# A change to a kernel

A Trainium2 kernel in Tile. Each change is traced through the code before it is run; then its result is given, and at the end why.

## The inputs

From the reference program:

~~~python
D_MODEL = 1024
BATCH = 1
SEQ = 512
DEPTH = 2
GRID_W = 64
CTX_LEN = 256
N_MIXERS = 3
EPS = 1e-6
N_HEADS = 16
N_KV_HEADS = 4
HEAD_DIM = D_MODEL // N_HEADS
Q_PER_KV = N_HEADS // N_KV_HEADS
QKV_DIM = (N_HEADS + 2 * N_KV_HEADS) * HEAD_DIM
ROPE_THETA = 10000.0
Q_BLOCK = 128
POOL_WINDOWS = (2, 4, 8, 16)
POOL_GROUP = D_MODEL // len(POOL_WINDOWS)
SSM_D_INNER = 2 * D_MODEL
SSM_HEAD_DIM = 64
SSM_HEADS = SSM_D_INNER // SSM_HEAD_DIM
SSM_GROUPS = 4
SSM_HPG = SSM_HEADS // SSM_GROUPS
SSM_STATE = 128
SSM_CONV = 4
SSM_CHUNK = 128
SSM_GN = SSM_GROUPS * SSM_STATE
SSM_CONV_DIM = SSM_D_INNER + 2 * SSM_GN
SSM_IN_DIM = SSM_D_INNER + SSM_CONV_DIM + 2 * SSM_HEADS
DT_MIN = 0.001
DT_MAX = 0.1
MOE_GROUPS = 4
MOE_EXPERTS_PER_GROUP = 8
MOE_EXPERTS = MOE_GROUPS * MOE_EXPERTS_PER_GROUP
MOE_TOPK = 2
MOE_HIDDEN = 512
MOE_BLOCK = 256
N_ATTN_LAYERS = (DEPTH + 2) // N_MIXERS
N_POOL_LAYERS = (DEPTH + 1) // N_MIXERS
N_SSM_LAYERS = DEPTH // N_MIXERS
~~~

The reference program's inputs, by name, type and shape:

~~~text
x: float32 [1, 512, 1024]
c: float32 [1, 1024]
ctx: float32 [1, 256, 1024]
c_ctx: float32 [1024]
w_ada: float32 [2, 1024, 6144]
b_ada: float32 [2, 6144]
norm_mix_g: float32 [2, 1024]
norm_ffn_g: float32 [2, 1024]
final_norm_g: float32 [1024]
attn_w_qkv: float32 [1, 1024, 1536]
attn_w_o: float32 [1, 1024, 1024]
attn_q_norm_g: float32 [1, 64]
attn_k_norm_g: float32 [1, 64]
pool_w: float32 [1, 4, 256, 256]
pool_scale: float32 [1, 1024]
ssm_w_in: float32 [0, 1024, 5184]
ssm_conv_w: float32 [0, 4, 3072]
ssm_conv_b: float32 [0, 3072]
ssm_dt_bias: float32 [0, 2, 32]
ssm_a_log: float32 [0, 2, 32]
ssm_d: float32 [0, 2, 32]
ssm_norm_g: float32 [0, 2048]
ssm_w_out: float32 [0, 2048, 1024]
moe_w_router_group: float32 [2, 1024, 4]
moe_w_router_expert: float32 [2, 1024, 32]
moe_w_gate_up: float32 [2, 32, 1024, 1024]
moe_w_down: float32 [2, 32, 512, 1024]
~~~

## The kernel

This version passes the check below. Parts that the changes do not touch are left out, as marked.

~~~python
from collections import deque
from contextlib import ExitStack
import numpy as np
import concourse.bass as bass
import concourse.tile as tile
from concourse import bacc, mybir
from concourse.bass import ds
from concourse.bass_utils import run_bass_kernel_spmd
F32 = mybir.dt.float32
F32R = mybir.dt.float32r
BF16 = mybir.dt.bfloat16
I32 = mybir.dt.int32
# ... lines 13 to 16 left out
D = 1024
KD = D // 128
SEQ = 512
NT = SEQ // 128
# ... lines 21 to 23 left out
HD = 64
# ... lines 25 to 47 left out
_C = {}
_off = 0
for _n, _w in (("ident", 128), ("iota", SEQ), ("tcol", NT), ("w8", EPG), ("w4", NG),
               ("edge", 4 * 16), ("tri", 128), ("cos", NT * HD), ("sin", NT * HD)):
    _C[_n] = (_off, _off + _w)
    _off += _w
NCONST = _off
def make_consts():
    c = np.zeros((128, NCONST), np.float32)
    def put(n, v):
        a, b = _C[n]
        c[:, a:b] = v
    p = np.arange(128)
    put("ident", np.eye(128))
    put("tri", p[:, None] < p[None, :])
# ... lines 63 to 69 left out
    nf = HD // 4
# ... lines 71 to 74 left out
    cs = np.repeat(np.cos(ang), 2, axis=1).reshape(NT, 128, HD).transpose(1, 0, 2)
    sn = np.sin(ang)
    sn = np.stack([-sn, sn], axis=-1).reshape(NT, 128, HD).transpose(1, 0, 2)
    put("cos", cs.reshape(128, -1))
    put("sin", sn.reshape(128, -1))
    return c
class Stream:
# ... lines 82 to 86 left out
    def add(self, src, shape, key=None):
        self.todo.append((src, shape, key))
    def fill(self, limit=None):
        if limit is not None:
            self.limit = limit
        while self.todo and self.out < self.limit:
            src, shape, key = self.todo.popleft()
            t = self.pool.tile(shape, F32, tag="s8", name="wt")
            for z, part in enumerate(src if isinstance(src, list) else [src]):
                self.nc.sync.dma_start(t[:, z] if isinstance(src, list) else t, part)
            self.ready.append((key, t))
            self.out += 1
    def get(self, *key):
        while True:
            for n, (k, t) in enumerate(self.ready):
                if not key or k == key:
                    del self.ready[n]
                    return t
            self.fill(max(self.limit, self.out + 1))
    def done(self, n=1):
        self.out -= n
        self.fill()
def bcast_rows(ap, n):
    return bass.AP(tensor=ap.tensor, offset=ap.offset, ap=[[0, 128], [1, n]])
# ... lines 111 to 116 left out
class Banks:
    def __init__(self, pool, bufs, names=None):
        self.pool, self.bufs, self.names = pool, bufs, names or {}
    def tile(self, shape, dt, tag=None, name=None, bufs=None):
        tag = self.names.get(tag, tag)
        return self.pool.tile(shape, dt, tag=tag, name=name, bufs=self.bufs[tag])
class Fixed:
    def __init__(self, banks):
        self.tiles = {t: [banks.tile([128, 512], F32, tag=t, name="f" + t) for _ in range(n)] for t, n in banks.bufs.items()}
        self.n = dict.fromkeys(self.tiles, 0)
    def tile(self, shape, dt, tag=None, name=None, bufs=None):
        self.n[tag] += 1
        return self.tiles[tag][self.n[tag] % len(self.tiles[tag])]
class Kernel:
    def __init__(self, tc, a, out, stop=None):
        self.tc, self.nc, self.a, self.out, self.stop = tc, tc.nc, a, out, stop
    def build(self):
        tc, nc, a = self.tc, self.nc, self.a
        with ExitStack() as es:
            self.es = es
            pool = lambda s, name, bufs=1, **k: s.enter_context(tc.tile_pool(name=name, bufs=bufs, **k))
            self.pool = pool
            self.cp = pool(es, "const")
            self.dp = pool(es, "dram", space=bass.MemoryType.DRAM)
            self.sm = pool(es, "small", 2)
# ... lines 142 to 149 left out
            with ExitStack() as sm:
                self.mp = pool(sm, "moe", 1)
                self.pm = Banks(pool(sm, "psmoe", 1, space=PSUM),
                                {"g": 1, "u": 1, "t": 1, "y": 2, "ga": 1, "c": 2}, {"tr": "y", "lg": "ga"})
# ... lines 154 to 166 left out
    def load_x(self):
        self.xt = [self.big([128, 2, D], F32, "x") for _ in range(2)]
# ... lines 169 to 172 left out
    def load_consts(self):
        nc, a, cp = self.nc, self.a, self.cp
        ca = _C["edge"][1]
        self.cst = cp.tile([128, ca], F32, name="cst")
        rows = self.rowsA = cp.tile([96, 128], F32, name="rowsA")
        nc.sync.dma_start(self.cst[:, :128], a["consts"][:, :128])
        for i, n in enumerate(("c", "c_ctx")):
            nc.sync.dma_start(rows[8 * i:8 * i + 8], a[n].rearrange("(k p) -> k p", p=128))
        self.xc = self.big([128, NC_, D], F32, "xc")
# ... lines 182 to 184 left out
        nc.sync.dma_start(rows[48:96], a["b_ada"][0].rearrange("(k p) -> k p", p=128))
        g = lambda n: self.cst[:, _C[n][0]:_C[n][1]]
        self.ident, self.iota = g("ident"), g("iota")
        self.tcol, self.w8, self.w4, self.edge = g("tcol"), g("w8"), g("w4"), g("edge")
        self.tri_b = cp.tile([128, 128], BF16, name="tri_b")
        self.ones_b = cp.tile([128, 128], BF16, name="ones_b")
        nc.vector.memset(self.ones_b, 1.0)
        self.ones = cp.tile([128, 32], F32, name="ones")
        nc.vector.memset(self.ones, 1.0)
        self.cols = cp.tile([128, 144], F32, name="cols")
        self.AB = {}
        self.AB2 = {}
        self.gates = cp.tile([128, 512], F32, name="gates")
        nc.gpsimd.memset(self.gates, 0.0)
    def gate_biases(self, i, queue):
        for h, m in enumerate((2, 5)):
            queue.dma_start(self.gates[64 * h:64 * h + 64].rearrange("(j c) n -> j c n", c=32)[:, 0],
                              self.a["b_ada"][i, m * D:(m + 1) * D].rearrange("(j n) -> j n", j=2))
    def load_late_consts(self):
        n = self.cst.shape[1]
        self.nc.sync.dma_start(self.cst[:, 128:], self.a["consts"][:, 128:n])
    def plan_stream(self):
        a = self.a
        st = self.st = Stream(self.nc, self.s8)
        def ada(i, b, ks=range(KD)):
            for k in ks:
                st.add(a["w_ada"][i][k * 128:(k + 1) * 128, b * 2048:(b + 1) * 2048], [128, 2048], ("ada", i, b, k))
        def qkv(n):
            for h in range(2):
                st.add(a["attn_w_qkv"][h * 512:(h + 1) * 512, n * 512:(n + 1) * 512].rearrange("(k p) n -> p k n", p=128),
                       [128, 4, 512], ("qkv", n, h))
        def ada_half(z):
            for q in range(4):
                rows = a["w_ada"][0][q * 256:(q + 1) * 256, :2048].rearrange("(s p) (m h n) -> s p m h n", s=2, m=2, h=2)
                st.add([rows[s, :, :, z] for s in range(2)], [128, 2, 2, 512], ("ada0", z, q))
# ... lines 220 to 228 stand in the diff
        ada(0, 2)
        ada(1, 0)
        def out(n, h):
            st.add(a["attn_w_o"][:, 4 * h:4 * h + 4, n * 512:(n + 1) * 512], [128, 4, 512], ("out", n, h))
        ada(1, 1, [0])
        out(0, 0)
        ada(1, 1, [1])
        out(0, 1)
        ada(1, 1, [2])
        out(1, 0)
        out(1, 1)
        ada(1, 1, range(3, KD))
        def up(i, p):
            if p in ENDS:
                for k in range(KD):
                    st.add([rows2(a["moe_w_gate_up"][i, e], k // 2)[:, k % 2] for e in (2 * p, 2 * p + 1)], [128, 2, D])
                return
            for q in range(4):
                for e in (2 * p, 2 * p + 1):
                    st.add(rows2(a["moe_w_gate_up"][i, e], q), [128, 2, D])
        def down(i, p):
# ... lines 250 to 253 left out
                               [128, 2, 2, 512])
                return
            for q in range(2):
                for e in (2 * p, 2 * p + 1):
                    st.add(rows2(a["moe_w_down"][i, e], q), [128, 2, D])
        for i in range(2):
            for p in range(NPAIR):
                up(i, p)
                down(i, p)
            if i == 0:
                ada(1, 2)
    def cond_columns(self, ps):
        nc = self.nc
        nc.scalar.activation(self.rowsA[0:16], self.rowsA[0:16], AF.Silu)
        p = ps.tile([128, 512], F32, tag="tr", name="pc")
        nc.tensor.transpose(p[:, :96], self.rowsA, self.ident[:96, :96])
        nc.vector.tensor_copy(self.cols[:, :96], p[:, :96])
        self.cond = self.cp.tile([128, KD, 32], F32, name="cond")
# ... lines 272 to 307 stand in the diff
        self.ada_ib = i, b
        self.ada_ps = ps.tile([128, 512], F32, tag=tag, name="ada_ps")
        self.ada_k = 0
    def ada_part(self):
        nc = self.nc
        k, j = divmod(self.ada_k, 4)
        if j == 0:
            self.ada_w = self.st.get("ada", *self.ada_ib, k)
        nc.tensor.matmul(self.ada_ps[32 * j:32 * j + 32], self.cond[:, k], self.ada_w[:, j * 512:(j + 1) * 512],
                         start=(k == 0), stop=(k == KD - 1), tile_position=(0, 32 * j))
        if j == 3:
            self.st.done()
        self.ada_k += 1
        if self.ada_k == 4 * KD:
            self.ada_rows = self.sm.tile([128, 512], F32, name="ada_rows", bufs=1)
            nc.vector.tensor_copy(self.ada_rows, self.ada_ps)
    def ada_sums(self, i, b, other=()):
# ... lines 325 to 327 left out
        for k in range(KD):
            w = self.st.get("ada", i, b, k)
            for j in range(4):
                q = slice(j * 512, (j + 1) * 512)
                if k in other:
                    nc.scalar.activation(w[:, q] if k else acc[:, q], w[:, q], AF.Copy, scale=self.cond[:, k, 0:1])
                    if k:
                        nc.gpsimd.tensor_tensor(acc[:, q], acc[:, q], w[:, q], op=ALU.add)
                elif k == 0:
                    nc.vector.tensor_scalar(acc[:, q], w[:, q], self.cond[:, k, 0:1], None, op0=ALU.mult)
                else:
                    nc.vector.scalar_tensor_tensor(acc[:, q], w[:, q], self.cond[:, k, 0:1], acc[:, q], op0=ALU.mult, op1=ALU.add)
                if j == 3:
                    self.st.done()
                yield
    def ada_sums2(self, i, b):
# ... lines 344 to 346 left out
        for k in range(KD):
            w = self.st.get("ada", i, b, k)
            u, v = slice(0, ADA_CUT), slice(ADA_CUT, 2048)
            if k:
                nc.vector.scalar_tensor_tensor(acc[:, u], w[:, u], self.cond[:, k, 0:1], acc[:, u], op0=ALU.mult, op1=ALU.add)
                nc.scalar.activation(w[:, v], w[:, v], AF.Copy, scale=self.cond[:, k, 0:1])
                nc.gpsimd.tensor_tensor(acc[:, v], acc[:, v], w[:, v], op=ALU.add)
            else:
                nc.vector.tensor_scalar(acc[:, u], w[:, u], self.cond[:, k, 0:1], None, op0=ALU.mult)
                nc.scalar.activation(acc[:, v], w[:, v], AF.Copy, scale=self.cond[:, k, 0:1])
            self.st.done()
            yield
    def ada_total(self, i, b, no_dve=False):
        nc = self.nc
        p = self.bank("tr")
        acc = self.acc.popleft()
        for j in range(4):
            nc.tensor.matmul(p[32 * j:32 * j + 32], self.ones, acc[:, j * 512:(j + 1) * 512], start=True, stop=True,
                             tile_position=(0, 32 * j))
        rows = self.sm.tile([128, 512], F32, name="ada_rows", bufs=1)
        (nc.scalar.copy if no_dve else nc.vector.tensor_copy)(rows, p)
        return lambda: self.ada_place(i, b, rows, self.ps3, no_dve=no_dve)
    def ada_some(self, n):
        for _ in range(n):
            k = next(self.ada, None)
            if k is None:
                return
            if k == 0:
                self.ada_begin(self.ps, 0, 1)
# ... lines 376 to 379 left out
            if k == 4 * KD:
                self.ada_end(self.ps3)
    def ada_end(self, ps, tag="tr"):
        self.ada_place(*self.ada_ib, self.ada_rows, ps, tag)
    def ada_place(self, i, b, rows, ps, tag="tr", no_dve=False):
        nc = self.nc
        eng = nc.gpsimd if no_dve else nc.vector
        if b:
            q = slice(64 * (b - 1), 64 * b)
            eng.tensor_tensor(self.gates[q], self.gates[q], rows[q], op=ALU.add)
        p = ps.tile([128, 512], F32, tag=tag, name="pa")
        pv = p.rearrange("p (n j c) -> p n j c", n=4, c=32)
        for n in range(4):
            nc.tensor.transpose(p[:, n * 128:(n + 1) * 128], rows[:, n * 128:(n + 1) * 128], self.ident)
        gains = {1: self.cols[:, 16 + 8 * i:24 + 8 * i], 4: self.cols[:, 32 + 8 * i:40 + 8 * i]}
        tv = lambda z: z.rearrange("p (j n) -> p n j", j=2)
        for m in (2 * b, 2 * b + 1):
            if m in (2, 5):
                continue
            t = self.cp.tile([128, KD], F32, name=f"mod{i}{m}")
            j0 = 2 * (m % 2)
            bias = self.cols[:, 48 + 48 * i + 8 * m:56 + 48 * i + 8 * m]
            src = pv[:, :, j0:j0 + 2, 0]
            if no_dve:
                nc.scalar.copy(tv(t), src)
                src = tv(t)
            eng.tensor_tensor(tv(t), src, tv(bias), op=ALU.add)
# ... lines 407 to 409 left out
    def row_bcast(self, bank, m, g, eng=None):
        nc = self.nc
        for h in range(2):
            j = (0 if m == 2 else 2) + h
            p = bank("tr")
            nc.tensor.matmul(p, self.ident[:, 32 * j:32 * j + 1].to_broadcast([128, 128]), self.gates, start=True, stop=True)
            (nc.scalar.copy if eng is nc.scalar else nc.vector.tensor_copy)(g[:, h * 512:(h + 1) * 512], p)
    def rstd_steps(self, r, ss, first, name):
        nc, sm, n = self.nc, self.sm, r.shape[1]
        v, t = (sm.tile([128, n], F32, name=name + z) for z in "vt")
        nc.vector.scalar_tensor_tensor(v, ss, 1.0 / D, first, op0=ALU.mult, op1=ALU.add)
# ... lines 421 to 428 left out
    def rstd_of(self, ss, n, d, name, fill=None):
        nc, sm = self.nc, self.sm
        v = sm.tile([128, n], F32, name=name + "v")
        nc.vector.tensor_scalar(v, ss, 1.0 / d, EPS, op0=ALU.mult, op1=ALU.add)
        r = sm.tile([128, n], F32, name=name + "r")
        nc.scalar.activation(r, v, AF.Sqrt)
        if fill:
            fill()
        nc.vector.reciprocal(r, r)
        t = sm.tile([128, n], F32, name=name + "t")
        nc.vector.tensor_mul(t, r, r)
        nc.vector.tensor_mul(t, t, v)
        nc.vector.tensor_scalar(t, t, -0.5, 1.5, op0=ALU.mult, op1=ALU.add)
        nc.vector.tensor_mul(r, r, t)
        return r
    def sumsq(self, xs, outs):
        nc = self.nc
        ss = self.sm.tile([128, len(xs)], F32, name="ss")
        for j, x in enumerate(xs):
            junk = outs[j]
            if j % 2 == 0:
                nc.scalar.activation(junk, x, AF.Square, accum_out=ss[:, j:j + 1])
            else:
                nc.vector.scalar_tensor_tensor(junk, x, 1.0, x, op0=ALU.mult, op1=ALU.mult, accum_out=ss[:, j:j + 1])
        return ss
    def big(self, shape, dt, name):
        return self.s8.tile(shape, dt, tag="s8", name=name)
    def split(self, w, hi, lo, eng=None):
        self.nc.scalar.activation(hi, w, AF.Copy)
        (eng or self.nc.vector).tensor_tensor(lo, w, hi.bitcast(F32), op=ALU.subtract)
    def weight_parts(self, *key, engs=(None,)):
        whl, steps = {}, []
        def step(h, k):
            if k == 0:
                w = self.st.get(*key, h)
                for part in range(2):
                    whl[part, h] = self.big([128, 4, 512], F32R, "whl")
                whl[h] = w
            self.split(whl[h][:, k], whl[0, h][:, k], whl[1, h][:, k], engs[k % len(engs)])
            if k == 3:
                self.st.done()
        return whl, deque(lambda h=h, k=k: step(h, k) for h in range(2) for k in range(4))
    def matmul3(self, p, lhs, whl, ks=range(KD)):
        for k in ks:
            for n, (pa, pb) in enumerate(((0, 0), (0, 1), (1, 0))):
                self.nc.tensor.matmul(p, lhs(pa, k), whl[pb, k // 4][:, k % 4], start=(k + n == 0), stop=(k == KD - 1 and n == 2))
    def attention_layer(self, sa):
# ... lines 476 to 480 left out
        self.ps = Banks(pool(sa, "psA", 1, space=PSUM), {"o": 1, "ada": 1}, {"lg": "ada"})
        with ExitStack() as s1:
            self.ps3 = Banks(pool(s1, "psP", 1, space=PSUM), {"mm": 4, "tr": 2})
            self.project(s1)
        self.ps3 = Banks(pool(sa, "psS", 1, space=PSUM), {"S": 2, "PT": 2}, {"tr": "PT"})
        with ExitStack() as s2:
            self.pp = pool(s2, "P", 2)
            self.attend()
        self.yp = pool(sa, "y", 4)
        self.norm_attended()
    def project(self, s1):
        nc, a, st, pool, sm, ps, ps3 = self.nc, self.a, self.st, self.pool, self.sm, self.ps, self.ps3
        ap = self.ap
        tp = pool(s1, "tmpA", 1)
        rest = self.big([128, 6 * NT * HD + 256], F32, "rest")
        rope = rest[:, 128:128 + 2 * NT * HD].rearrange("p (a t d) -> p a t d", a=2, d=HD)
        rows1 = rest[:48, 128 + 2 * NT * HD:256 + 2 * NT * HD]
        tabs = {n: rest[:, 256 + z * NT * HD:256 + (z + 2) * NT * HD].rearrange("p (a t d) -> p a t d", a=2, d=HD)
                for z, n in ((2, "q"), (4, "k"))}
        gq = ap.tile([128, 2, HD], F32, name="gq")
        ident_r = ap.tile([128, 128], F32R, name="ident_r")
# ... lines 502 to 516 stand in the diff
        xnj = lambda j: xn[j // 2][:, j % 2]
        def square(js, n, eng, ss):
            x, o = self.xc[:, js[n] - NT] if js[n] >= NT else self.x(js[n]), xnj(js[n])
            if eng is nc.scalar:
                nc.scalar.activation(o, x, AF.Square, accum_out=ss[:, n:n + 1])
            else:
                nc.vector.scalar_tensor_tensor(o, x, 1.0, x, op0=ALU.mult, op1=ALU.mult, accum_out=ss[:, n:n + 1])
        def scale(js, n, eng, r):
            x, o = self.xc[:, js[n] - NT] if js[n] >= NT else self.x(js[n]), xnj(js[n])
            if eng is nc.scalar:
# ... lines 527 to 532 stand in the diff
        square(js, 1, nc.vector, ss)
        r = self.rstd_of(ss, 2, D, "n2")
        scale(js, 0, nc.vector, r)
        scale(js, 1, nc.scalar, r)
        hT, ph = {}, {}
        def h_turn(cond, k):
            j0, n = ((0, NT), (NT, NC_))[cond]
            if cond == 0:
                p = ps3.tile([128, 512], F32, tag="tr", name="ph")
            else:
                if k % 2 == 0:
                    ph["c"] = ps3.tile([128, 512], F32, tag="mm" if k < 4 else "tr", name="ph")
                p = ph["c"][:, (k % 2) * 256:(k % 2 + 1) * 256]
            for j in range(n):
                nc.tensor.transpose(p[:, j * 128:(j + 1) * 128], xnj(j0 + j)[:, k * 128:(k + 1) * 128], self.ident)
            ph[cond, k] = p
        def h_make(cond, k):
            tg = f"q{k % 3 + 1}"
            h32 = tp.tile([128, 512], F32, tag=tg, bufs=2, name="h32")
            if cond == 0:
                if k % 4 == 0:
                    for part in range(2):
                        hT[part, k // 4] = self.big([128, 4, SEQ], F32R, "hT")
                hi, lo = (hT[z, k // 4][:, k % 4] for z in range(2))
            else:
                hi, lo = (hT[z, 2][:, k:k + 2].rearrange("p k t -> p (k t)") for z in range(2))
            w = 512 // (1 + cond)
            for z in range(1 + cond):
# ... lines 561 to 587 stand in the diff
            if j < NT:
                self.matmul3(p, lambda z, k: hT[z, k // 4][:, k % 4, j * 128:(j + 1) * 128], whl, ks)
            else:
                self.matmul3(p, lambda z, k: hT[z, 2][:, k, (j - NT) * 128:(j - NT + 1) * 128], whl, ks)
            return p
        def turned(ch, j, p, meanwhile):
            nh, tab = (8, tabs["q"]) if ch < 2 else (NKV, tabs["k"])
            w = nh * HD
            sq = tp.tile([128, 512], F32, tag="q2", name="sq", bufs=2)
            nc.scalar.activation(sq[:, :w], p[:, :w], AF.Square)
            placed()
            if self.v is None:
                self.v = self.big([128, NT + NC_, NKV * HD], F32, "v")
            if ch == 2:
                nc.scalar.activation(self.v[:, j], p[:, 256:512], AF.Copy)
            ss = sm.tile([128, nh], F32, name=f"ssh{nh}")
            nc.vector.tensor_reduce(ss, heads(sq[:, :w]), axis=AX, op=ALU.add)
            r = self.rstd_of(ss, nh, HD, f"h{nh}", meanwhile)
            q1 = tp.tile([128, 8, HD], F32, name="q1", bufs=2)[:, :nh]
            nc.vector.tensor_tensor(q1, heads(p[:, :w]), r[:, :, None].to_broadcast([128, nh, HD]), op=ALU.mult)
            if j >= NT:
                nc.vector.tensor_tensor(q1, q1, gq[:, 1][:, None, :].to_broadcast([128, nh, HD]), op=ALU.mult)
                return ch, j, q1, None
            q2 = tp.tile([128, 8, HD], F32, name="q2", bufs=2)[:, :nh]
            for e in range(2):
                nc.gpsimd.tensor_tensor(q2[:, :, e::2], q1[:, :, 1 - e::2],
                                        tab[:, 1, j, e::2][:, None, :].to_broadcast([128, nh, HD // 2]), op=ALU.mult)
            q3 = tp.tile([128, 8, HD], F32, name="q3", bufs=2)[:, :nh]
            nc.vector.tensor_tensor(q3, q1, tab[:, 0, j][:, None, :].to_broadcast([128, nh, HD]), op=ALU.mult)
            return ch, j, q3, q2
        def parted(ch, j, q3, q2, eng=nc.vector):
            if q2 is not None:
                q = q3 if eng is nc.vector else rest[:, 128:128 + 8 * HD].rearrange("p (h d) -> p h d", d=HD)
                eng.tensor_tensor(q, q3, q2, op=ALU.add)
                q3 = q
            hl = ap.tile([128, 8, 2, HD], F32R, name="hl")
            if eng is nc.gpsimd:
                eng.tensor_copy(hl[:, :, 0], q3)
                eng.tensor_tensor(hl[:, :, 1], q3, hl[:, :, 0].bitcast(F32), op=ALU.subtract)
            elif ch < 2:
                self.split(q3, hl[:, :, 0], hl[:, :, 1])
            else:
                self.split(q3[:, :, None, :].to_broadcast([128, NKV, 2, HD]), hl[:, :NKV], hl[:, NKV:])
            return ch, j, hl
        def place(ch, j, hl):
            tok = slice(j * 128, (j + 1) * 128)
            if self.kT is None:
                self.kT = [self.big([128, 2, NKEY], F32R, "kT") for _ in range(4)]
            if ch < 2 and j == 0:
                self.qT[ch] = [self.big([128, 4, SEQ], F32R, "qT") for _ in range(2)]
            for h4 in range(2):
                pt = self.ps3.tile([128, 512], F32R, tag="tr", name="pqt")
                for h in range(4):
                    nc.tensor.transpose(pt[:, h * 128:(h + 1) * 128], hl[:, 4 * h4 + h].rearrange("p a d -> p (a d)"), ident_r)
                if ch < 2:
                    later.append((self.qT[ch][h4][:, :, tok], pt.rearrange("p (h t) -> p h t", h=4)))
                else:
                    for kp in range(2):
                        later.append((self.kT[2 * kp + h4][:, :, tok],
                                      pt[:, kp * 256:(kp + 1) * 256].rearrange("p (h t) -> p h t", h=2)))
        later = []
# ... lines 649 to 666 stand in the diff
            def meanwhile():
                if n - 2 in P2:
                    P3[n - 2] = parted(*P2.pop(n - 2))
                if work:
                    work.popleft()()
            if n - 1 in P1:
                P2[n - 1] = turned(*P1.pop(n - 1), meanwhile)
            else:
                meanwhile()
            if work:
                work.popleft()()
# ... lines 678 to 690 stand in the diff
            h_turn(1, k)
        half[4] = product(*seq[4], whl, ps.tile([128, 512], F32, tag="o", name="pmm"), range(4))
        work.popleft()()
        for k in (4, 6):
            h_make(1, k)
            work.popleft()()
        work.popleft()()
        nxt, work = self.weight_parts("qkv", 0)
        for n, (ch, j) in enumerate(seq):
            if n in (6, 10):
                while work:
                    work.popleft()()
                whl, (nxt, work) = nxt, self.weight_parts("qkv", 1) if n < 10 else (None, deque())
            P1[n] = ch, j, product(ch, j, whl, half[n], range(4, KD)) if n in half else product(ch, j, whl)
            if n < 2:
                for k in (4 + 2 * n, 5 + 2 * n):
# ... lines 707 to 714 stand in the diff
        N = len(seq)
        self.ada_some(16)
        others(N, None)
        placed()
        hl = parted(*P2.pop(N - 1), nc.gpsimd)
        self.last = lambda: (place(*hl), placed())
        nc.scalar.activation(sm.tile([128, 1], F32, name="warm", bufs=1), self.ones[:, 0:1], AF.Exp)
        self.ada_some(ADA_FIRST)
    def attend(self):
        nc, st, sm, ps, ps3 = self.nc, self.st, self.sm, self.ps, self.ps3
        NK = NT + NC_
        steps = [(kp, qt, gp, kvl) for kp in range(2) for qt in range(NT) for gp in range(2) for kvl in range(2)]
        P, pT, o, S, mx, total, R, over = {}, {}, {}, {}, {}, {}, {}, []
        def scores(n):
            kp, qt, gp, kvl = steps[n]
            P[n] = self.pp.tile([128, 2, NKEY], F32, name="P")
            for g in range(2):
                s = S[n, g] = ps3.tile([128, 1024], F32, tag="S", name="S")
# ... lines 733 to 736 left out
                m = mx[n, g] = sm.tile([128, 1], F32, name="mx", bufs=4)
                nc.vector.tensor_reduce(m, s[:, :NKEY], axis=AX, op=ALU.max, negate=True)
        def expo(n):
            _, _, gp, kvl = steps[n]
            if n % 4 == 0:
                total[n // 4] = sm.tile([128, 4, 2], F32, name="total")
# ... lines 743 to 745 left out
        def turn(n, c2):
            if c2 == 0:
                pT[n] = self.big([128, NK, 256], F32, "pT")
            pt = ps3.tile([128, 2, 256], F32, tag="PT", name="PT")
            for cc in range(2):
                for g in range(2):
                    c = 2 * c2 + cc
                    nc.tensor.transpose(pt[:, cc, g * 128:(g + 1) * 128], P[n][:, g, c * 128:(c + 1) * 128], self.ident)
            return pT[n][:, 2 * c2:2 * c2 + 2], pt
        def values(n, cs):
            kp, qt, gp, _ = steps[n]
            if gp == 0 and cs[0] == 0:
                o[n // 4] = ps.tile([128, 512], F32, tag=("o", "ada")[n // 4 % 2], name="o")
            for c in cs:
                for kvl in range(2):
                    nc.tensor.matmul(o[n // 4][64 * kvl:64 * kvl + 64, gp * 256:(gp + 1) * 256],
                                     self.v[:, c, (2 * kp + kvl) * HD:(2 * kp + kvl + 1) * HD], pT[n - 1 + kvl][:, c],
                                     start=(c == 0), stop=(c == NK - 1), tile_position=(0, 64 * kvl))
# ... lines 764 to 771 left out
        def inverse(q):
# ... lines 773 to 775 left out
            nc.gpsimd.tensor_copy(t[:, 0].rearrange("p (g e d) -> p g e d", g=4, e=2), s[:, :, :, None].to_broadcast([128, 4, 2, HD]))
            R[q] = t
        def turn_inverse(q):
            t = R[q]
            r = ps.tile([128, 512], F32, tag=("ada", "o")[q % 2], name="r")
            for g in range(4):
                nc.tensor.transpose(r[:, g * 128:(g + 1) * 128], t[:, 0, g * 128:(g + 1) * 128], self.ident)
            nc.scalar.copy(t[:, 1], r)
        self.ssh = [sm.tile([128, NT], F32, name=f"ssx{h}", bufs=1) for h in range(2)]
# ... lines 785 to 790 left out
        for n in range(N + 3):
# ... lines 792 to 810 left out
            if 0 < n <= N:
                d = turn(n - 1, 2)
                (nc.vector.tensor_copy if n % 2 else nc.scalar.copy)(*d)
# ... lines 814 to 820 left out
            if n == N - 9:
                w1, work = self.weight_parts("out", 0, engs=(nc.gpsimd,))
            if N - 9 < n < N:
                st.limit = 2
                work.popleft()()
# ... lines 826 to 837 left out
            if n == N - 1:
                self.load_x()
                w2, work = self.weight_parts("out", 1, engs=(nc.gpsimd,))
            if n >= N - 1:
                out[n - N + 1] = self.out_product(n - N + 1, w1)
            if n >= N:
                self.out_add(0, n - N, out.pop(n - N))
                half_square(n - N)
                for _ in range(3):
                    if work:
                        work.popleft()()
# ... lines 849 to 851 left out
    def norm_attended(self):
        nc, st, sm = self.nc, self.st, self.sm
        w2, out, half_square, sums = self.attended
        st.fill(8)
# ... lines 856 to 861 left out
        for j in range(NT):
            self.out_add(1, j, self.out_product(j, w2))
            if j == 1:
                st.fill(10)
# ... lines 866 to 873 left out
            ss = sm.tile([128, 1], F32, name="ss1")
            nc.vector.tensor_add(ss, self.ssh[0][:, j:j + 1], self.ssh[1][:, j:j + 1])
            r.append(self.rstd_of(ss, 1, D, f"n1{j}"))
# ... lines 877 to 880 left out
        st.fill(12)
# ... lines 882 to 885 left out
        self.split_norm(3, r[3], self.big([128, D], F32, "y3"))
# ... lines 887 to 890 left out
    def bank(self, tag):
        return (self.ps if tag == "lg" else self.ps3).tile([128, 512], F32, tag=tag, name="pb")
    def prepare_out(self):
        self.gw = self.big([128, 2, D], F32, "gw")
        self.nc.sync.dma_start(self.gw[:, 0], bass.AP(tensor=self.row.tensor, offset=self.row.offset, ap=[[0, 128], [1, D]]))
# ... lines 896 to 898 left out
    def out_product(self, j, whl):
        p = self.ps3.tile([128, 512], F32, tag="S", name="po")
        self.matmul3(p, lambda z, k: self.ohl[k // 4, j // 2][:, z, k % 4, j % 2 * 128:(j % 2 + 1) * 128], whl)
        return p
    def out_add(self, n, j, p):
        nc = self.nc
        sl = slice(n * 512, (n + 1) * 512)
# ... lines 906 to 908 left out
    def router(self, i, dst):
        nc = self.nc
        A, B = self.AB[i, 4, 0], self.AB[i, 3, 0]
        p = self.bank("tr")
        self.wr = lambda k: dst[:, k * (NG + NE):k * (NG + NE) + 128]
        for k in range(KD):
            nc.tensor.matmul(p[:, :128], B[:, k:k + 1].to_broadcast([128, 128]), self.wr(k), start=(k == 0), stop=(k == KD - 1))
        m = p[:, 128:128 + 2 * KD].rearrange("p (z q k) -> p z k q", z=2, k=2)
        for z, t in enumerate((A, B)):
            for k in range(2):
                for c in range(2):
                    nc.tensor.matmul(m[64 * c:64 * c + 64, z, k], self.ident[:, k::2], t[:, c::2], start=True, stop=True,
                                     tile_position=(0, 64 * c))
        self.AB2[i] = self.cp.tile([128, 2 * KD], F32, name=f"mod2{i}")
        nc.vector.tensor_copy(self.AB2[i], p[:, 128:128 + 2 * KD])
        self.bw = self.sm.tile([128, NG + NE], F32, name="bw", bufs=1)
        nc.vector.tensor_copy(self.bw, p[:, :NG + NE])
        w = dst[:, :KD * (NG + NE)].rearrange("p (k n) -> p k n", n=NG + NE)
        nc.vector.tensor_tensor(w, w, A[:, :, None].to_broadcast([128, KD, NG + NE]), op=ALU.mult)
    def norm_begin(self):
        self.parts = [[], []]
        self.L = self.sm.tile([128, NT, NG + NE], F32, name="L", bufs=1)
        self.lg = self.bank("lg")
    def split_norm(self, j, r, y=None):
        nc = self.nc
        if j % 2 == 0:
            for z in range(2):
                self.parts[z].append(self.big([128, 2, D], F32R, "xnp"))
        hi, lo = (self.parts[z][j // 2][:, j % 2] for z in range(2))
        nc.scalar.activation(in_two(hi), by_two(self.x(j)), AF.Copy, scale=r)
        if y is None:
            for k in range(2):
                nc.vector.scalar_tensor_tensor(in_two(lo)[:, :, k], by_two(self.x(j))[:, :, k], r, in_two(hi.bitcast(F32))[:, :, k],
                                               op0=ALU.mult, op1=ALU.subtract)
        else:
            nc.scalar.activation(in_two(y), by_two(self.x(j)), AF.Copy, scale=r)
            nc.gpsimd.tensor_tensor(lo, y, hi.bitcast(F32), op=ALU.subtract)
    def turn_half(self, j, h, eng=None):
        nc = self.nc
        p = self.bank("tr")
        for k in range(4):
            nc.tensor.transpose(p[:, k * 128:(k + 1) * 128], self.x(j)[:, (4 * h + k) * 128:(4 * h + k + 1) * 128], self.ident)
        t = self.yp.tile([128, 512], F32, name="xT", bufs=3)
        nc.scalar.copy(t, p)
# ... lines 953 to 961 left out
    def route(self):
        nc, mp, pm, v = self.nc, self.mp, self.pm, self.nc.vector
        t = lambda shape, name, dt=F32: mp.tile([128] + shape, dt, name="r_" + name)
        b = lambda z, n: z.unsqueeze(len(z.shape)).to_broadcast(list(z.shape) + [n])
# ... lines 966 to 990 left out
        def spread(to, of):
            v.tensor_tensor(to.rearrange("p j (g e) -> p j g e", g=NG), of[:, :, None, :].to_broadcast([128, NT, NG, EPG]), b(og, EPG),
# ... lines 993 to 998 left out
        for j in range(NT + 1):
            for z in range(min(j + 1, NT)):
                nc.tensor.matmul(pr[:, j * NE:(j + 1) * NE], self.tri_b if z == j else self.ones_b, M[:, z],
# ... lines 1002 to 1011 left out
    def shares(self):
# ... lines 1013 to 1016 left out
        v.tensor_tensor(pg, G, self.m4[:, :, None].to_broadcast([128, NT, NG]), op=ALU.subtract)
# ... lines 1018 to 1030 left out
        whl = t([2, 2, NT], "whl", F32R)
        v.tensor_copy(whl[:, 0], w)
        v.tensor_tensor(whl[:, 1], w, whl[:, 0].bitcast(F32), op=ALU.subtract)
        return whl
    def slots(self):
# ... lines 1036 to 1038 left out
        oh, rk, whl = self.oh, self.rk, self.shares()
# ... lines 1040 to 1077 left out
    def up(self, xe, off, weights, after=lambda k: None):
# ... lines 1079 to 1100 left out
    def down(self, aT, weights, w, gf, after=lambda k: None):
        nc, mp, pm = self.nc, self.mp, self.pm
        py = [pm.tile([128, 512], F32, tag="y", name="py") for _ in range(2)]
# ... lines 1104 to 1128 left out
            p = pm.tile([128, 512], F32, tag=tags[j % len(tags)], name="pc")
# ... lines 1130 to 1134 left out
    def last_down(self, aT, w, gf, inv, after):
        nc, mp, pm, st = self.nc, self.mp, self.pm, self.st
        ss = [self.sm.tile([128, NT], F32, name=f"sq{h}") for h in range(2)]
        P = self.scatter(inv)
        py = [pm.tile([128, 512], F32, tag="y", name="py") for _ in range(2)]
# ... lines 1140 to 1150 left out
        def added(h, then=None):
            ps = [pm.tile([128, 512], F32, tag=t, name="pc") for t in ("c", "g", "c", "u")]
# ... lines 1153 to 1185 left out
    def overflow(self, i, gf):
# ... lines 1187 to 1193 left out
        with tc.For_i(CAP, n, CAP):
            nc.vector.tensor_scalar(rko, rko, -float(CAP), None, op0=ALU.add)
            whl = self.shares()
# ... lines 1197 to 1244 left out
        nc, st = self.nc, self.st
# ... lines 1246 to 1319 left out
    def scaled(self, norms, outs):
        nc = self.nc
        engs = nc.vector, None, nc.vector, nc.gpsimd
# ... lines 1323 to 1327 left out
    def pool_layer(self, norms):
        nc, mp, pm, st, sm, pw = self.nc, self.mp, self.pm, self.st, self.sm, self.pw
# ... lines 1330 to 1332 left out
        def ada(n):
# ... lines 1334 to 1337 left out
        PAD = 16
# ... lines 1339 to 1350 left out
        def sums(k, ab, eng):
# ... lines 1352 to 1354 left out
            w, lo, hi = 2, 1, SEQ + 2 * PAD
            while w < WINDOWS[g]:
                o = w // 2
                eng.tensor_tensor(other[:, lo + o:hi - o], c[:, lo:hi - 2 * o], c[:, lo + 2 * o:hi], op=ALU.add)
                c, other, w, lo, hi = other, c, 2 * w, lo + o, hi - o
# ... lines 1360 to 1367 left out
        def project(g):
            ps = []
# ... lines 1370 to 1377 left out
        ss = sm.tile([128, NT, 4], F32, name="ss16")
# ... lines 1379 to 1443 left out
        st4 = sm.tile([128, NT], F32, name="ss4")
        nc.vector.tensor_reduce(st4, ss, axis=AX, op=ALU.add)
# ... lines 1446 to 1511 left out
~~~

## The check

Each version is built for the chip and then run in the instruction-level simulator with its race detector on. The run must end, and the outputs must be finite and agree with the reference within bounds. A version can fail by a data race, a semaphore race, a deadlock, NaN or inf, wrong values, a read of memory that it has not written, or a refusal by the build. The simulator fills memory that was never written with NaN and refuses most reads of bytes that still belong to an earlier tile. Tile gives a tile its slot at its first write; tiles of one tag take their slots in the order in which the code first writes them, while other ready work may be reordered; a deadlock over slots is found when the kernel is built.

## Change 1, to the kernel above

~~~diff
--- before.py
+++ after.py
@@ -220,9 +220,10 @@
         def qkv_half(n, h):
             st.add(a["attn_w_qkv"][h * 512:(h + 1) * 512, n * 512:(n + 1) * 512].rearrange("(k p) n -> p k n", p=128),
                    [128, 4, 512], ("qkv", n, h))
+        qkv_half(2, 0)
         for z in range(2):
             ada_half(z)
-            qkv_half(2, z)
+        qkv_half(2, 1)
         qkv(0)
         qkv(1)
         ada(0, 1)
@@ -272,36 +273,39 @@
         nc.vector.memset(self.cond, 0.0)
         for c in range(2):
             nc.vector.tensor_copy(self.cond[:, :, c], self.cols[:, 8 * c:8 * c + 8])
-    def first_half(self, z):
+    def first_part(self, z, q):
+        nc = self.nc
+        if q == 0:
+            self.first_ps = self.ps.tile([128, 512], F32, tag="ada", name="ada_ps")
+        w = self.st.get("ada0", z, q)
+        for s in range(2):
+            for m in range(2):
+                j = 2 * m + s
+                nc.tensor.matmul(self.first_ps[32 * j:32 * j + 32], self.cond[:, 2 * q + s], w[:, s, m], start=(q == 0),
+                                 stop=(q == 3), tile_position=(0, 32 * j))
+        self.st.done()
+        if q == 3:
+            self.first_rows = self.sm.tile([128, 512], F32, name="ada_rows", bufs=1)
+            nc.vector.tensor_copy(self.first_rows[:, :256], self.first_ps[:, :256])
+            nc.scalar.copy(self.first_rows[:, 256:], self.first_ps[:, 256:])
+    def first_turned(self, z):
         nc = self.nc
         if z == 0:
-            self.first_ps = self.ps.tile([128, 512], F32, tag="ada", name="ada_ps")
-            self.first_rows = self.sm.tile([128, 512], F32, name="ada_rows", bufs=1)
-            nc.gpsimd.memset(self.first_rows, 0.0)
-        for q in range(4):
-            w = self.st.get("ada0", z, q)
-            for s in range(2):
-                for m in range(2):
-                    j = 2 * m + z
-                    nc.tensor.matmul(self.first_ps[32 * j:32 * j + 32], self.cond[:, 2 * q + s], w[:, s, m], start=(q + s == 0),
-                                     stop=(q == 3 and s == 1), tile_position=(0, 32 * j))
-            self.st.done()
-        for m, copy in ((0, nc.vector.tensor_copy), (1, nc.scalar.copy)):
-            j = slice(32 * (2 * m + z), 32 * (2 * m + z) + 32)
-            copy(self.first_rows[j], self.first_ps[j])
-    def first_turned(self, z):
-        nc = self.nc
-        p = self.ps3.tile([128, 512], F32, tag="tr", name="pa")
-        pv = p.rearrange("p (n j c) -> p n j c", n=4, c=32)
+            self.pairs = self.cp.tile([128, 2, 2], F32, name="pairs")
+            v = self.ident.rearrange("p (m s c) -> p m s c", m=2, s=2)
+            nc.vector.tensor_tensor(self.pairs, v[:, :, 0, :2], v[:, :, 1, :2], op=ALU.add)
+        p = self.ps3.tile([128, 512], F32, tag="tr" if z else "mm", name="pa")
+        pv = p[:, :16].rearrange("p (n m c) -> p n m c", n=4, m=2)
         for n in range(4):
-            nc.tensor.transpose(p[:, n * 128:(n + 1) * 128], self.first_rows[:, n * 128:(n + 1) * 128], self.ident)
+            nc.tensor.matmul(p[:, 4 * n:4 * n + 4], self.first_rows[:, n * 128:(n + 1) * 128], self.pairs.rearrange("p m c -> p (m c)"),
+                             start=True, stop=True)
         h = slice(4 * z, 4 * z + 4)
         for cond in (1, 0):
             for m in range(2):
                 if z == 0:
                     self.AB[0, m, cond] = self.cp.tile([128, KD], F32, name=f"mod0{m}{cond}")
                 t = self.AB[0, m, cond][:, h]
-                nc.vector.tensor_tensor(t, pv[:, :, 2 * m + z, cond], self.cols[:, 48 + 8 * m:56 + 8 * m][:, h], op=ALU.add)
+                nc.vector.tensor_tensor(t, pv[:, :, m, cond], self.cols[:, 48 + 8 * m:56 + 8 * m][:, h], op=ALU.add)
                 if m:
                     nc.vector.scalar_tensor_tensor(t, t, 1.0, self.cols[:, 16:24][:, h], op0=ALU.add, op1=ALU.mult)
     def ada_begin(self, ps, i, b, tag="ada"):
@@ -502,15 +506,14 @@
         nc.vector.tensor_copy(ident_r, self.ident)
         self.acc = deque()
         self.ada = iter(range(4 * KD + 1))
-        st.fill(4)
         self.load_x()
+        nc.sync.dma_start(rest[:, :128 + 2 * NT * HD], a["consts"][:, _C["tri"][0]:_C["sin"][1]])
+        nc.sync.dma_start(rows1, a["b_ada"][1].rearrange("(k p) -> k p", p=128))
+        for i, n in enumerate(("attn_q_norm_g", "attn_k_norm_g")):
+            nc.sync.dma_start(gq[:, i], bcast_rows(a[n], HD))
         st.fill(10)
         st.limit = 3
-        nc.sync.dma_start(rest[:, :128 + 2 * NT * HD], a["consts"][:, _C["tri"][0]:_C["sin"][1]])
-        nc.sync.dma_start(rows1, a["b_ada"][1].rearrange("(k p) -> k p", p=128))
         self.gate_biases(0, nc.sync)
-        for i, n in enumerate(("attn_q_norm_g", "attn_k_norm_g")):
-            nc.sync.dma_start(gq[:, i], bcast_rows(a[n], HD))
         self.load_late_consts()
         self.cond_columns(ps3)
         xn = [self.big([128, 2, D], F32, "xn") for _ in range(3)]
@@ -527,6 +530,18 @@
                 nc.scalar.activation(o, x, AF.Copy, scale=r[:, n:n + 1])
             else:
                 eng.tensor_scalar(o, x, r[:, n:n + 1], 0.0, op0=ALU.mult, op1=ALU.add)
+        def make_tabs():
+            nc.gpsimd.tensor_copy(self.tri_b, rest[:, :128])
+            p = ps3.tile([128, 512], F32, tag="tr", name="pc")
+            nc.tensor.transpose(p[:, :48], rows1, self.ident[:48, :48])
+            nc.vector.tensor_copy(self.cols[:, 96:], p[:, :48])
+            nc.gpsimd.tensor_scalar(gq[:, 0], gq[:, 0], HD ** -0.5, 0.0, op0=ALU.mult, op1=ALU.add)
+            for i, n in ((1, "k"), (0, "q")):
+                tcs = tabs[n]
+                nc.gpsimd.tensor_tensor(tcs[:, 0], rope[:, 0], gq[:, i][:, None, :].to_broadcast([128, NT, HD]), op=ALU.mult)
+                for e in range(2):
+                    nc.gpsimd.tensor_tensor(tcs[:, 1, :, e::2], rope[:, 1, :, e::2],
+                                            gq[:, i, 1 - e::2][:, None, :].to_broadcast([128, NT, HD // 2]), op=ALU.mult)
         js = (4, 5)
         ss = sm.tile([128, 2], F32, name="ss2")
         square(js, 0, nc.scalar, ss)
@@ -561,27 +576,26 @@
                 A, B = (self.AB[0, m, cond][:, k + z:k + z + 1] for m in (1, 0))
                 nc.scalar.activation(h32[:, z * w:(z + 1) * w], ph.pop((cond, k + z)), AF.Identity, bias=B, scale=A)
             nc.vector.tensor_copy(hi, h32)
-            (nc.vector if k % 4 < 2 else nc.gpsimd).tensor_tensor(lo, h32, hi.bitcast(F32), op=ALU.subtract)
+            nc.vector.tensor_tensor(lo, h32, hi.bitcast(F32), op=ALU.subtract)
+        js = range(NT)
+        ss = sm.tile([128, NT], F32, name="ss4")
+        for j in range(NT):
+            square(js, j, (nc.scalar, nc.vector)[j % 2], ss)
         for k in range(4):
             h_turn(1, k)
+        r = self.rstd_of(ss, NT, D, "n4")
+        for j, eng in enumerate((nc.scalar, nc.vector, nc.vector, nc.scalar)):
+            scale(js, j, eng, r)
         for part in range(2):
             hT[part, 2] = self.big([128, KD, CTX], F32R, "hTc")
-        js = range(NT)
-        ss = sm.tile([128, NT], F32, name="ss4")
-        self.first_half(0)
-        square(js, 0, nc.scalar, ss)
-        self.first_turned(0)
-        h_make(1, 0)
-        h_make(1, 2)
-        whl, work = self.weight_parts("qkv", 2, engs=(nc.vector, nc.gpsimd))
-        square(js, 1, nc.vector, ss)
-        square(js, 2, nc.scalar, ss)
+        whl, work = self.weight_parts("qkv", 2)
         for _ in range(4):
             work.popleft()()
-        square(js, 3, nc.vector, ss)
-        r = self.rstd_of(ss, NT, D, "n4")
-        for j, eng in enumerate((nc.scalar, nc.gpsimd, nc.vector, nc.gpsimd)):
-            scale(js, j, eng, r)
+        make_tabs()
+        for k in range(2):
+            h_turn(0, k)
+        for q in range(4):
+            self.first_part(0, q)
         heads = lambda z: z.rearrange("p (h d) -> p h d", d=HD)
         def product(ch, j, whl, p=None, ks=range(KD)):
             p = p or self.ps3.tile([128, 512], F32, tag="mm", name="pmm")
@@ -649,18 +663,6 @@
         def placed():
             while later:
                 nc.scalar.activation(*later.pop(0), AF.Copy)
-        def make_tabs():
-            nc.gpsimd.tensor_copy(self.tri_b, rest[:, :128])
-            p = ps3.tile([128, 512], F32, tag="tr", name="pc")
-            nc.tensor.transpose(p[:, :48], rows1, self.ident[:48, :48])
-            nc.vector.tensor_copy(self.cols[:, 96:], p[:, :48])
-            nc.gpsimd.tensor_scalar(gq[:, 0], gq[:, 0], HD ** -0.5, 0.0, op0=ALU.mult, op1=ALU.add)
-            for i, n in ((1, "k"), (0, "q")):
-                tcs = tabs[n]
-                nc.gpsimd.tensor_tensor(tcs[:, 0], rope[:, 0], gq[:, i][:, None, :].to_broadcast([128, NT, HD]), op=ALU.mult)
-                for e in range(2):
-                    nc.gpsimd.tensor_tensor(tcs[:, 1, :, e::2], rope[:, 1, :, e::2],
-                                            gq[:, i, 1 - e::2][:, None, :].to_broadcast([128, NT, HD // 2]), op=ALU.mult)
         seq = [(2, 4), (2, 5)] + [(ch, j) for ch in (2, 0, 1) for j in range(NT)]
         P1, P2, P3 = {}, {}, {}
         def others(n, work):
@@ -678,13 +680,21 @@
             while P3:
                 place(*P3.pop(min(P3)))
         half = {}
-        for n in range(2):
-            half[n] = product(*seq[n], whl, ks=range(4))
-        for k in range(4):
+        self.first_turned(0)
+        h_make(1, 0)
+        h_make(1, 2)
+        for k in range(2):
+            h_make(0, k)
+        half[0] = product(*seq[0], whl, ks=range(4))
+        for k in range(2, 4):
             h_turn(0, k)
             h_make(0, k)
+        half[1] = product(*seq[1], whl, ks=range(4))
+        self.first_part(1, 0)
+        self.first_part(1, 1)
         half[2] = product(*seq[2], whl, ks=range(4))
-        self.first_half(1)
+        self.first_part(1, 2)
+        self.first_part(1, 3)
         half[3] = product(*seq[3], whl, ks=range(4))
         self.first_turned(1)
         for k in range(4, KD):
@@ -707,8 +717,6 @@
                     h_turn(0, k)
                 for k in (4 + 2 * n, 5 + 2 * n):
                     h_make(0, k)
-            if n == 1:
-                make_tabs()
             for m in (n - 1,) if n < 5 else (4, 5) if n == 5 else (n,):
                 if m >= 0:
                     others(m, work if n > 1 else None)
~~~

### Trace

1. Hunks in order.
- `plan_stream`: the order becomes qkv(2,0), ada0 z=0 q=0..3, ada0 z=1 q=0..3, qkv(2,1). Keys and shapes stay.
- `first_half` becomes `first_part(z, q)`: PSUM tag "ada", the `sm` tile "ada_rows", and row group `j = 2*m + s`.
- `first_turned`: a new `cp` tile `pairs`, matmuls in place of transposes, 16 columns of a bank tagged "mm" (z=0) or "tr" (z=1).
- `project` DMA order: `st.fill(4)` goes, and the `rest`, `rows1` and `gq` loads come before `st.fill(10)`.
- `make_tabs` is defined and called earlier; it takes one "tr" bank.
- `h_make`: `lo` always on the Vector engine. Squares and scales of the four token tiles come earlier. `weight_parts` has its default engine.
- The schedule of `h_turn`, `h_make`, `first_part` and `product` is rearranged; the late `make_tabs` call goes.

2. Stream. Does any `get` find a missing key, or does the count stall? `st.fill(10)` queues exactly the ten tiles: 1 + 4 + 4 + 1. `get` scans `ready` by key, so order is free. After `st.limit = 3`, the first split pass calls `done` at k=3: out 9. `first_part(0,0..3)` brings 5. `first_part(1,0)` gives 4, (1,1) gives 3, (1,2) gives 2 and fills qkv(0,0), (1,3) fills qkv(0,1). Each `get("ada0", z, q)` is matched by one `self.st.done()`, and qkv(2,1) is still in `ready` for the fifth `work.popleft()()`.

3. Slots of "s8". First writes in code order: xc, two x, rest, ten wt make 14; xn[2], xn[0], xn[1] make 17; whl hi and lo make 19. Then qkv(2,0) is released, four ada tiles go, hTc adds two and hT adds two. The slot count is left out. If there were fewer than 19, could whl wait on something that waits on whl? The four ada releases come from `first_part(0, q)`, whose matmuls read only `self.cond` and `w` and write the "ada" bank. It writes no s8 tile and reads no whl. The PE work in front, `h_turn(1,k)`, the `rows1` transpose and `h_turn(0,0..1)`, reads xn, whose writes precede whl. From these reads and writes alone no cycle is seen; a total cannot be formed.

4. PSUM tag "mm", four buffers. First writes: `h_turn(1,0)`, `h_turn(1,2)`, pa of `first_turned(0)`, half[0], half[1], half[2], half[3]. The first four fit at once. half[1], half[2] and half[3] take the banks of `h_turn(1,0)`, `h_turn(1,2)` and pa, whose readers, `h_make(1,0)`, `h_make(1,2)` and the additions inside `first_turned(0)`, all stand before half[0]. half[4] is in "o", so all four halves can stay held.

5. PSUM tag "tr", two buffers: pc of `cond_columns`, pc of `make_tabs`, `h_turn(0,0)`, `h_turn(0,1)`, `h_turn(0,2)`, `h_turn(0,3)`, pa for z=1, then context turns 4 and 6. `h_turn(0,2)` needs `h_make(0,0)`, which comes earlier in `for k in range(2): h_make(0, k)`. pa needs the bank of `h_turn(0,2)`, freed by `h_make(0,2)`. Each reader is printed before the next taker.

6. Tag "ada", one buffer. The z=1 tile is made at `first_part(1,0)`; the z=0 readers are the two copies at q==3. Those copies have the Vector and Scalar engines reading columns 0:256 and 256:512 of one bank over all quadrants. Is this a collision? The Trainium skill's PSUM page says reads against reads collide, even at disjoint columns. Both reads are of one tile, and Tile orders two engines on one bank of one tensor, so a semaphore separates them. Slower, not unsafe.

7. Accumulation bits. For each j, q=0 carries `start=(q == 0)` and q=1..3 do not. Four groups are open in one bank, but j selects quadrant 32j, and the PSUM page makes the cleared region bank × written quadrant. With M=32 each group owns its quadrant. Row-tile trouble does not arise: each has K=128 at `tile_position=(0, 32 * j)`.

8. Values. First trip q=0,s=0: `cond[:, 0]` with w[:,0,m] goes to row group 2m. s=1: chunk 1 goes to group 2m+1. Last trip q=3: chunks 6 and 7. So group 2m holds even chunks and 2m+1 odd chunks of modulation m. `pairs[p, m, c]` is ident at column 64m+c plus ident at 64m+32+c, so it has ones at partitions 64m+c and 64m+32+c. The matmul with lhsT `first_rows[:, n*128:...]` ([128,128]) and a [128,4] moving operand gives out[i, 2m+c] = the sum of both halves at column 128n+i. The view `(n m c)` with n=4, m=2 leaves c=2, which fits 16 columns. `pv[:, :, m, cond]` is [128,4] and goes to `h = slice(4*z, 4*z+4)`; feature z*512+128n+i is column 4z+n. Correct.

9. Is anything in `first_rows` or `first_ps` unwritten, given that the memset is gone? The four row groups cover 128 partitions × 512 columns, since `self.cond[:, k]` has 32 columns, zeroed by memset. A 0 × NaN product would need an unwritten row, and there is none. Columns 16 and up of p are not read. The four `start=True` matmuls in p clear bits only, and nothing accumulates there.

10. `first_rows` reuse: "ada_rows" with `bufs=1`, written for z=0, read by `first_turned(0)`, rewritten at `first_part(1,3)`, which follows in code. Later `ada_part` rewrites it after `first_turned(1)`. No handle to an old tile is read after its successor.

11. `make_tabs` early. It reads rest[:, :640] (128+256+256), rows1 at columns 640:768, and gq. All are loaded by the moved DMAs before the call. It writes tabs at 768:1280 and 1280:1792, inside the 1792 columns and clear of rope at 128:640. Names `ps3`, `rope`, `tabs`, `rows1`, `gq` exist there. `parted(..., nc.gpsimd)` overwrites rope only at the end. GpSimd touches no PSUM; the PSUM copy is `nc.vector`.

12. Products. half[0] and half[1] need hT[z,2] rows 0..3, from `h_make(1,0)` and `h_make(1,2)`; hTc is allocated before. half[2], half[3] need hT[z,0] rows 0..3: k=0,1 before half[0], k=2,3 before half[1]. whl[.,0] is split by four `popleft` calls. The other four steps remain: one, two in the k loop, one. h_make(1,2) pops keys (1,2) and (1,3), both set. AB columns 0..3 come from `first_turned(0)`, the rest from `first_turned(1)` before `h_make(1,4)`.

13. Squares and `js`: calls for (4,5) finish at `scale(js, 1, ...)` before `js` is rebound; functions take js as an argument. xn[j//2] for j 0..3 is scaled before `h_turn(0,k)`. The junk written by `square` is overwritten by `scale` first.

14. Weighing. No fault was found. The riskiest new access is the pair-summing matmul over `first_rows` with no zero fill; it is closed by the four row groups `self.first_ps[32 * j:32 * j + 32]`, which cover every row. What remains open is the hidden slot count, where no cycle is seen from the reads and writes alone. Forecast: it passes.

Verdict before the run: it passes the check (chance of passing: 87 in 100).

### Result

The version passed the check. It also gave the right result on a Trainium2 chip.

## Why change 1 passed

A near version deadlocked:

~~~text
DeadlockException: Deadlock detected!
Tile pa_253 (needed by I-254, InstMatmult from kernel.py::300) is waiting for a slot of tag 'tr' of pool 'psP' (bufs=2); all of that tag's slots are held by ph_221, ph_226.
If the tiles on a line above must be live at the same time, raise bufs= for their tag or give some of them another tag.
  line 1517, in kernel: nc = program(a)
  line 1512, in program: with tile.TileContext(nc) as tc:
~~~

From that version to this one:

~~~diff
--- before.py
+++ after.py
@@ -295,5 +295,5 @@
             v = self.ident.rearrange("p (m s c) -> p m s c", m=2, s=2)
             nc.vector.tensor_tensor(self.pairs, v[:, :, 0, :2], v[:, :, 1, :2], op=ALU.add)
-        p = self.ps3.tile([128, 512], F32, tag="tr", name="pa")
+        p = self.ps3.tile([128, 512], F32, tag="tr" if z else "mm", name="pa")
         pv = p[:, :16].rearrange("p (n m c) -> p n m c", n=4, m=2)
         for n in range(4):
~~~

The place most easily broken is the bank for `pa` in `first_turned(0)`. Before that call the code has issued `h_turn(0, k)` for k = 0 and 1, which fill both buffers of "tr" in `psP`. Their only readers are `h_make(0, 0)` and `h_make(0, 1)`, which take `A` and `B` from `self.AB`, and those columns are written in `first_turned(0)` from `pa`. With `pa` in "tr", each side waits for the other.

That is the near version's message: `pa_253` waits for a slot of tag 'tr', all held by `ph_221, ph_226`, which from the code are likely the tiles of `h_turn(0, 0)` and `h_turn(0, 1)`. Only `tag="tr" if z else "mm"` differs. The "mm" tag has four buffers; before `pa`, only `h_turn(1, 0)` and `h_turn(1, 2)` have taken one each, so `pa` is the third and needs no release. `half[0]` is the fourth, and later takers find the readers of earlier tiles already issued.

For z = 1, `pa` stays in "tr", because `h_make(0, 2)` and `h_make(0, 3)` stand before `first_turned(1)` and need only what z = 0 wrote. The deciding rule comes from the code and the message: a tile whose reader needs a later tile's result must not hold that tile's last slot.

The trace in hindsight. In step 3 the detail that all the PE work in front reads `xn` is off, since the `rows1` transpose reads `rest`, which is also written before `whl`. Step 4 decided the case: it lists `pa` third among the takers of four "mm" buffers. Step 5 lists the "tr" takers in the right order, recounted, but never asks why z = 0 could not stand among them: it does not state that the readers of `h_turn(0, 0)` and `h_turn(0, 1)` need `first_turned(0)`. Step 14 named the pair-summing matmul as riskiest, where the near run shows the tag of `pa`. Step 3 rested on the left-out "s8" count; the pass settles that this order fits. The chip run gave the right result, which supports steps 7 to 9.

To carry over. When turns are moved ahead of the step that makes their scale and bias, count the buffers of the tag that this step's own PSUM tile takes, with the turned tiles still held.
